# A change to a kernel

A Trainium2 kernel in raw Bass. Each change is traced through the code before it is run; then its result is given, and at the end why.

## The inputs

From the reference program:

~~~python
D_MODEL = 1024
BATCH = 1
SEQ = 256
DEPTH = 2
GRID_W = 64
CTX_LEN = 256
N_MIXERS = 2
EXPAND = 2
D_INNER = EXPAND * D_MODEL
HG_HEAD_DIM = 128
HG_HEADS = D_INNER // HG_HEAD_DIM
HG_CHUNK = 32
N_HG_LAYERS = (DEPTH + 1) // 2
MLA_NOPE_DIM = 128
MLA_ROPE_DIM = 64
MLA_V_DIM = 128
MLA_HEADS = D_INNER // MLA_V_DIM
MLA_Q_RANK = D_MODEL // 4
MLA_KV_RANK = D_MODEL // 8
MLA_SCALE = (MLA_NOPE_DIM + MLA_ROPE_DIM) ** -0.5
N_MLA_LAYERS = DEPTH // 2
ROPE_THETA = 10000.0
ROPE_AXIS_DIM = MLA_ROPE_DIM // 2
Q_BLOCK = 128
NORM_EPS = 1e-6
N_Q_HEADS = 8
N_KV_HEADS = 2
HEAD_DIM = 64
Q_PER_KV = N_Q_HEADS // N_KV_HEADS
ATTN_WIDTH = N_Q_HEADS * HEAD_DIM
KV_WIDTH = N_KV_HEADS * HEAD_DIM
WINDOW = 128
BLOCK = 128
ROPE_BASE = 10000.0
POOL_GROUPS = 4
POOL_GROUP_DIM = 64
POOL_WIDTH = POOL_GROUPS * POOL_GROUP_DIM
POOL_WINDOWS = (2, 4, 8, 16)
FOURIER_GROUPS = 4
FOURIER_GROUP_DIM = 64
FOURIER_WIDTH = FOURIER_GROUPS * FOURIER_GROUP_DIM
N_BRANCHES = 3
D_FF = 2816
def setup_inputs(seed=0):
    out = dict(first_inputs(seed))
    for name, value in second_inputs(seed + 1).items():
        if name != "x":
            out[name + "_2"] = value
    return out
def setup_inputs(seed=0):
    import zlib
    import numpy as np
    out = dict(_drawn_inputs(seed))
    spreads = {}
    factors = {'mla_qa_norm': 2.774,
     'ctx_2': 4.292,
     'norm_mix_2': 8.0,
     'norm_ffn_2': 8.0,
     'attn_sink_2': 8.0,
     'pool_scale_2': 8.0}
    for name, (base, spread) in spreads.items():
        noise = np.random.default_rng([zlib.crc32(name.encode()), seed]).standard_normal(out[name].shape)
        drawn = base * np.exp(spread * noise) if base else spread * noise
        out[name] = __import__('jax').numpy.asarray(drawn.astype(out[name].dtype))
    for name, factor in factors.items():
        out[name] = (out[name] * factor).astype(out[name].dtype)
    return out
~~~

## The kernel

This version passes the check below. Parts that the changes do not touch are left out, as marked.

~~~python
import concourse.bass as bass
from concourse import mybir
from contextlib import ExitStack, contextmanager
import numpy as np
D = 1024
KT = D // 128
CTX = 256
LAT = 256
T = CTX + LAT
NG = T // 128
EPS = 1e-6
HG_HEADS = 16
PAIRS = HG_HEADS // 2
# ... lines 14 to 104 left out
def build(nc, w, const, out):
# ... lines 106 to 109 left out
    with ctx:
# ... lines 111 to 279 left out
        ring.stage("hg_in", 5, 2048, PAIRS, [1] * 5)
# ... lines 281 to 283 left out
        ring.stage("mla_b", 2, 1280, PAIRS // 2, [5, 5])
# ... lines 285 to 357 left out
        def mod_tiles(i, s):
            if isinstance(i, int) and i == 0:
                return ("ada_w", 0, 2) if s == 0 else ("ada_w", 1, 0)
            if isinstance(i, int) and i == PAIRS - 1:
# ... lines 362 to 431 left out
        def _(sp):
# ... lines 433 to 469 left out
            with sp.Fori(1, PAIRS - 2) as i:
# ... lines 471 to 473 left out
            hg_turn_loads(PAIRS - 2)
            sp.wait_ge(strips_used, (PAIRS - 2) * 5 + (hg_first + 5))
            mod_load(PAIRS - 1, 0)
            hg_turn_loads(PAIRS - 1, True)
            sp.wait_ge(strips_used, (PAIRS - 1) * 5 + (hg_first + 4))
# ... lines 479 to 532 left out
        def ada_group_tensor(pe, t):
            for j in range(4):
# ... lines 535 to 546 left out
                elif j == 1:
# ... lines 548 to 550 left out
        def hg_mods_tensor(pe, i, idx):
# ... lines 552 to 561 left out
            elif idx in (3, 7):
# ... lines 563 to 603 left out
        def hg_project_tensor(pe, i, idx):
# ... lines 605 to 614 left out
            elif idx in (2, 3, 4, 5):
                pe.wait_ge(act_freed, idx - 1)
            elif idx >= 6:
# ... lines 618 to 842 left out
        def mla_pairs_tensor(pe):
# ... lines 844 to 846 left out
            def pair(p, j, t, more):
# ... lines 848 to 857 left out
                if more:
                    mla_project_tensor(pe, p + 1, 1 - j, t + j)
                for n, c in enumerate(C_ORDER):
                    if n == 2 and more:
# ... lines 862 to 871 left out
                if more:
# ... lines 873 to 879 left out
            with pe.Fori(0, PAIRS // 2 - 1) as t:
                for j in range(2):
                    pair(t * 2 + j, j, t, True)
            pair(PAIRS - 2, 0, PAIRS // 2 - 1, True)
            pair(PAIRS - 1, 1, PAIRS // 2 - 1, False)
# ... lines 885 to 893 left out
        def att_scores_tensor(pe, l, u):
# ... lines 895 to 899 left out
            elif u == 1:
# ... lines 901 to 1244 left out
        def _(pe):
# ... lines 1246 to 1271 left out
            def hg_turn_all(i):
                for idx in range(10):
                    if idx < 8:
                        hg_seven_tensor(pe, i, idx)
                    else:
                        hg_project_tensor(pe, i, idx)
                    if idx in (7, 9):
                        pe.wait_ge(mod_ready, i * 2 + (3 if idx == 7 else 4))
                    hg_core_after(pe, i - 1, idx)
                    hg_mods_tensor(pe, i, idx)
            with pe.Fori(1, PAIRS - 1) as i:
                hg_turn_all(i)
            hg_turn_all(PAIRS - 1)
            pe.wait_ge(act_freed, PAIRS * 6)
# ... lines 1286 to 1299 left out
            for idx, count in enumerate((4, 4, 4, 4, 2, 0, 2, 2, 0, EARLY)):
                hg_core_after(pe, PAIRS - 1, idx)
# ... lines 1302 to 1317 left out
            for l in range(2):
                n, c0 = T - CTX * l, CTX * l
                in_tensor(pe, l)
                attend_tensor(pe, l, lambda: spectra_tensor(pe, l))
                branches_tensor(pe, l)
                merge_tensor(pe, l)
                out_tensor(pe, l)
                up_tensor(pe, l)
                down_tensor(pe, l)
            norm_tensor(pe, "final_b", lambda k: hT[:, k, 128:256], ones, 128)
            final_tensor(pe, "_b")
        def hg_project_scalar(act, i, idx):
            wait_projected(act, i, idx)
            bank = ps[:, idx % 2, :]
            m = idx % 2
            first_turn = isinstance(i, int) and i == 0
            if idx < 4:
                d = 1 - idx // 2
                if idx == 0 and not first_turn:
                    act.wait_ge(unpacked, i)
                    act.wait_ge(moved, i)
                S.activation(f_st[:, d, m * T:m * T + T], bank, ACT.Sigmoid)
                S.activation(k_st[:, d, m * T:m * T + T], bank, ACT.Sigmoid, scale=-1.0).then_inc(act_freed, 1)
            elif idx < 8:
                if idx >= 6:
                    act.wait_ge(dve_freed, i * 4 + idx - 5)
                elif idx == 4 and not first_turn:
                    act.wait_ge(o_ready, raised(i * 2 - 2))
                S.activation(sg[:, m, :], bank, ACT.Sigmoid).then_inc(sig_ready, 1)
            else:
                S.activation(v_st[:, 2 * m:2 * m + 2, :], bank, ACT.Copy).then_inc(act_freed, 1)
        hg_whole = (f_st[:, 1, :], z_hg, q_st, f_st[:, 0, :])
        def hg_part(j, at, n):
            return hg_whole[j][:, at:at + n]
        def hg_one_scalar(act, i, j):
            act.wait_ge(one_full, nth(i, j))
            if j == 0:
                act.wait_ge(o_full, raised(i * 2 - 2))
                act.wait_ge(unpacked, i)
                act.wait_ge(moved, i)
            else:
                act.wait_ge(whole_ready, nth(i, j - 1))
            S.activation(P1_hg, ps[:, 0, 0:256], ACT.Copy).then_inc(one_kept, 1)
        def hg_seven_scalar(act, i, j):
            act.wait_ge(seven_full, nth(i, j))
            S.activation(P57_hg[:, 256:512], ps[:, 1, 256:512], ACT.Copy).then_inc(seven_kept, 1)
        def hg_two_scalar(act, i, j):
            act.wait_ge(two_full, nth(i, j))
            if j == 2:
                act.wait_ge(lv_full, i * 16 - 14)
            S.activation(hg_part(j, 0, 256), ps[:, 0, 0:256], ACT.Copy).then_inc(two_kept, 1)
        def hg_five_scalar(act, i, j):
            act.wait_ge(five_full, nth(i, j))
            S.activation(P57_hg[:, 0:256], ps[:, 1, 0:256], ACT.Copy).then_inc(five_kept, 1)
        def hg_signed_scalar(act, i, j):
            act.wait_ge(whole_ready, nth(i, j))
            if j in (0, 3):
                S.activation(k_st[:, 1 - j // 3, :], hg_whole[j], ACT.Sigmoid, scale=-1.0).then_inc(act_freed, 1)
                act.wait_ge(act_freed, i * 6 + (2 * (j // 3) + 1))
                S.activation(hg_whole[j], hg_whole[j], ACT.Sigmoid).then_inc(act_freed, 1)
                return
            if j == 1:
                act.wait_ge(o_ready, raised(i * 2 - 2))
            for m in range(2):
                if j == 2:
                    act.wait_ge(dve_freed, i * 4 + (m + 1))
                S.activation(sg[:, m, :], hg_part(j, m * T, T), ACT.Sigmoid).then_inc(sig_ready, 1)
        def hg_keys_scalar(act, i, term):
            if term == 1:
                act.wait_ge(unpacked, i + 1)
            else:
                act.wait_ge(merged, i * LEVELS + term - 1)
            h = 1 << (term - 1)
            S.activation(view(K_c, (2 * h, PC // (2 * h)), (h, 2), (1, h)), comb(Kw, h), ACT.Copy).then_inc(kc_ready, 1)
        def hg_mods_scalar(act, i, idx):
            if idx in (3, 7):
                s_ = idx // 4
                mod_keep_scalar(act, mod_number(i, s_), mod_bank(s_), mod_used, i * 4 + (2 * s_ + 2))
        def hg_turn_scalar(act, i):
            for n in range(4):
# ... lines 1398 to 1407 stand in the diff
        hg_root = (root, rstd)
        def post_scalar(act, name, first, sq, lo):
            def src(k):
                act.wait_ge(y_kept, first[k])
                return hT[:, k, lo:lo + 256]
            norm_scalar(act, name, src, lambda k: sq[:, k, :], 256, at=lo)
        def hg_close_scalar(act):
            for j in range(4):
                wait_strip(act, "hg_out", j, 0)
                S.activation(hT[:, j, :], ps[:, j, :], ACT.Copy).then_inc(y_kept, 1)
            for h in range(2):
                cols = slice(h * 256, h * 256 + 256)
                part = "_ab"[0] + "ab"[h]
                for j in range(4):
                    if h == 0:
                        act.wait_ge(half_full, j + 1)
                    else:
                        wait_strip(act, "hg_out", j, 1)
                    S.activation(hT[:, 4 + j, cols], ps[:, 4 - 4 * h + j, 0:256], ACT.Copy).then_inc(y_kept, 1)
                post_scalar(act, "hg_post" + part, [k + 1 + (4 * h if k >= 4 else 0) for k in range(8)], y_sq[:, :, cols], h * 256)
                def src(k):
                    act.wait_ge(x_added, 8 * h + k + 1)
                    return xT[:, k, cols]
                norm_scalar(act, "mla_pre" + part, src, lambda k: hT[:, k, cols], 256, at=h * 256)
                modulate_part_scalar(act, "mla_pre", part, mod_a[1], cols, h)
        def mla_close_scalar(act):
            def keep(t):
                for j in range(4):
                    wait_strip(act, "mla_out", j, t)
                    S.activation(hT[:, 4 * t + j, CTX:T], ps[:, 4 * t + j, 0:LAT], ACT.Copy).then_inc(y_kept, 1)
            keep(0)
            def ctx2(k):
                act.wait_ge(x_copied, KT + k // 2 + 1)
                return xT[:, k, 0:CTX]
            norm_scalar(act, "mix0_a", ctx2, lambda k: hT[:, k, 0:CTX], CTX)
            modulate_part_scalar(act, "mix0", "_a", mod_b[0][:, 0:8, :], slice(0, CTX), 0)
            keep(1)
            post_scalar(act, "mla_post", [12 + k + 1 for k in range(8)], z_sq, CTX)
            def src(k):
                act.wait_ge(x_added, 16 + k + 1)
                return xT[:, k, CTX:T]
            norm_scalar(act, "mix0_b", src, lambda k: hT[:, k, CTX:T], LAT, at=CTX)
            modulate_part_scalar(act, "mix0", "_b", mod_b[0][:, 0:8, :], slice(CTX, T), 1)
        def mla_scalar(act):
            with act.Fori(0, 2) as t:
                for j in range(4):
                    wait_strip(act, "mla_z", j, t)
                    act.wait_ge(z_kept, raised(t * 4 + max(j - 1, 0)))
                    S.activation(sgm[:, j % 2, :], ps[:, 3 + j % 2, :], ACT.Sigmoid).then_inc(z_signed, 1)
            act.wait_ge(in_dve_kept, 2)
            norm_scalar(act, "qa", lambda k: qa[:, k, :], lambda k: sqm[:, k * LAT:k * LAT + LAT], LAT)
            norm_scalar(act, "kva", lambda k: kva, lambda k: sqm[:, 2 * LAT:2 * LAT + T], T)
            def query_keep(p):
                act.wait_ge(mp_full, p * 5 + 1)
                S.activation(qn.rearrange("p h t -> p (h t)"), ps[:, 4, :], ACT.Copy).then_inc(mp_act_kept, 1)
            def keys_keep(p):
                for hd in range(2):
                    act.wait_ge(mp_full, p * 5 + 3 + hd)
                    S.activation(kn[:, hd, :], ps[:, 6 + hd, :], ACT.Copy).then_inc(mp_act_kept, 1)
            def pair(p, more):
                for n, c in enumerate(C_ORDER):
                    if n == 2 and more:
                        query_keep(p + 1)
                    act.wait_ge(s_max, p * 4 + n + 1)
                    S.activation(Pm[:, c, :], ps[:, c, :], ACT.Exp, scale=MLA_SCALE, bias=stm[:, c, 1:2],
                                 accum_out=stm[:, c, 2:3]).then_inc(s_exp, 1)
                if more:
                    keys_keep(p + 1)
                for n, c in enumerate(C_ORDER):
                    hd, qg = divmod(c, 2)
                    act.wait_ge(pt_full, p * 4 + n + 1)
                    S.activation(PTm[:, hd, :, qg * 128:qg * 128 + 128],
                                 ps[:, 2 + n % 2, :].rearrange("p (g q) -> p g q", g=NG), ACT.Copy).then_inc(pt_kept, 1)
            query_keep(0)
            keys_keep(0)
            with act.Fori(0, PAIRS // 2 - 1) as t:
                for j in range(2):
                    pair(t * 2 + j, True)
            pair(PAIRS - 2, True)
            pair(PAIRS - 1, False)
# ... lines 1488 to 1509 left out
                    S.activation(sc[:, u % 2, h2, k0:k0 + nk], ps[:, att_banks(u) + h2, k0:k0 + nk], ACT.Exp, scale=ATT_SCALE,
                                 bias=stb[:, u % 2, 1, c:c + 1], accum_out=stb[:, u % 2, 3, c:c + 1])
                S.activation(stb[:, u % 2, 2, 0:n], stb[:, u % 2, 2, 0:n], ACT.Exp).then_inc(s_exp, 1)
            def heads_out(j):
                act.wait_ge(pv_full, b["pv"] + (j + 1) * (3 - l))
                S.activation(brT[:, j, CTX * l:T], ps[:, att_out(j), CTX * l:T], ACT.Copy).then_inc(pv_kept, 1)
            exps(0)
            for u, (j, g) in enumerate(units):
                if u + 1 < len(units):
                    exps(u + 1)
                act.wait_ge(pt_full, b["ptf"] + 2 * u + 1)
                if u:
                    act.wait_ge(pv_full, b["pv"] + u)
                S.activation(PTb[:, 0, :], ps[:, 6, :], ACT.Copy).then_inc(pt_kept, 1)
                if u % 2 == 0:
                    act.wait_ge(pt_full, b["ptf"] + 2 * u + 2)
                    S.activation(PTb[:, 1, :], ps[:, 1, :], ACT.Copy).then_inc(k_turned, 1)
                if u and units[u - 1][0] < j:
                    heads_out(j - 1)
            heads_out(3)
        def branches_scalar(act, l):
            b = base(l)
            ns = 2 - l
            def four(ct):
                act.wait_ge(br_full, b["br"] + (3 * ns + 2 if ct == 0 else 4 * ns + 4))
                S.activation(brT[:, 6 + ct, l * 256:T], ps[:, (7, 4)[ct], l * 256:T], ACT.Copy).then_inc(br_act_kept, 1)
            four(0)
            for gp in range(2):
                act.wait_ge(br_full, b["br"] + 3 * ns + 2 + gp + 1)
                S.activation(brT[:, 4 + gp, l * 256:T], ps[:, (3, 6)[gp], l * 256:T], ACT.Identity,
                             scale=vecs[:, PSC + 2 * l + gp:PSC + 2 * l + gp + 1]).then_inc(br_act_kept, 1)
            four(1)
        def merge_scalar(act, l):
            n = T - CTX * l
            with act.Fori(0, 4) as t:
                for m in range(2):
                    act.wait_ge(mg_read, raised(t * 2 + (m + 8 * l)))
                    for j in range(3):
                        wait_merge(act, l, t, m, j)
                        S.activation(gts[:, j, 0:n], ps[:, j, 0:n], ACT.Sigmoid).then_inc(gates_ready, 1)
        def tap(l, k, f, part):
            at_ = f + CONV + (l * 3 + k) * 44 + part * FT
            return vecs[:, at_:at_ + 1]
        def up_scalar(act, l):
            n = T - CTX * l
            def gate(f):
                act.wait_ge(conv_ready, FT * l + f + 1)
                S.activation(sgf[:, f % 2, 0:n], acc[:, f % 2 * 2 + 1, 0:n], ACT.Sigmoid).then_inc(sf_ready, 1)
            for f in range(FT):
                act.wait_ge(strips_used, ring.stages[f"up{l}"]["first"] + f + 1)
                S.activation(P1_up[:, 0:n // 2], up_region(f, "P1", n // 2), ACT.Copy).then_inc(p1_kept, 1)
                act.wait_ge(c_ready, FT * l + f + 1)
                if f >= 2:
                    act.wait_ge(hid_ready, raised(FT * l + f - 1))
                for part in range(2):
                    S.activation(acc[:, f % 2 * 2 + part, 0:n], C_up[f % 2][:, part, 0:n], ACT.Identity,
                                 scale=tap(l, 1, f, part)).then_inc(tap_ready, 1)
                if f:
                    gate(f - 1)
            gate(FT - 1)
        @block.scalar
        def _(act):
            for rows, src in VSRC[0::2]:
                tile_, r0, r1 = rows
                act.dma_start(v_in[tile_][r0:r1, :], src).then_inc(vec_loaded, 16)
            act.dma_start(sink, bass.AP(w["attn_sink_2"].tensor, 0, [[0, 128], [1, 16]])).then_inc(vec_loaded, 16)
            def first_rows():
                mod_keep_scalar(act, 0, ps[:, 4, :], strips_used, ring.stages["ada0"]["first"] + 4)
            def conditions():
                act.wait_ge(vec_ready, 1)
                S.activation(sil, vecs[:, 0:32], ACT.Sigmoid).then_inc(sig_c, 1)
            def x_column(k):
                act.wait_ge(x_copied, k + 1)
                return xT[:, k, :]
            xcol = lambda k: xT[:, k, :]
            norm_scalar(act, "hg_pre", x_column, lambda k: hT[:, k, :], T, conditions)
            first_rows()
            mod_keep_scalar(act, 1, ps[:, 5, :], ada1_summed, 1)
            modulate_scalar(act, "hg_pre", mod_a[0], (0, 1))
            act.wait_ge(vec_loaded, 16 * N_VEC)
# ... lines 1590 to 1603 stand in the diff
                        hg_keys_scalar(act, i - 1, idx + 1)
                    hg_mods_scalar(act, i, idx)
                    if idx < 8 and idx % 2 == 0:
                        if j:
                            hg_signed_scalar(act, i, j - 1)
                        hg_two_scalar(act, i, j)
                    if idx == 7:
# ... lines 1611 to 1623 stand in the diff
            mla_close_scalar(act)
            def x_ready(l, name, part, cols):
                def src(k):
                    act.wait_ge(x_added, x_part(l, name, part, k))
                    return xT[:, k, cols]
                return src
            for l in range(2):
                c0 = CTX * l
                if l == 1:
                    for c, part in enumerate(("_a", "_b")):
                        cols = slice(c * 256, c * 256 + 256)
                        norm_scalar(act, "mix1" + part, x_ready(0, "down", part, cols), lambda k: hT[:, k, cols], 256, at=c * 256)
                        modulate_part_scalar(act, "mix1", part, mod_b[1][:, 0:8, :], cols, c)
                in_scalar(act, l)
                attend_scalar(act, l)
                branches_scalar(act, l)
                merge_scalar(act, l)
                for c, (part, lo, hi) in enumerate(halves(l)):
                    cols = slice(c0 + lo, c0 + hi)
                    norm_scalar(act, f"ffn{l}{part}", x_ready(l, "out", part, cols), lambda k: hT[:, k, lo:hi], hi - lo, at=lo)
                    modulate_part_scalar(act, f"ffn{l}", part, mod_b[l][:, 24:32, :], cols, c if l == 0 else 1)
                up_scalar(act, l)
            for g, (part, lo, hi) in enumerate(halves(1)):
                norm_scalar(act, "final" + part, x_ready(1, "down", part, slice(CTX + lo, CTX + hi)), lambda k: hT[:, k, lo:hi], 128, at=lo)
                for k in range(8):
                    act.wait_ge(normed, sq_base["final" + part] + k + 1)
                    S.activation(hT[:, k, lo:hi], hT[:, k, lo:hi], ACT.Identity, scale=vecs[:, FINAL + k:FINAL + k + 1]).then_inc(h_ready, 1)
                act.wait_ge(o_turned, 2 * g + 2)
                S.activation(o_out[:, g, 512:1024], ps[:, (6, 2)[g] + 1, :], ACT.Copy).then_inc(out_copied, 1)
        def hg_unpack_vector(dve, st, i):
            first = isinstance(i, int) and i == 0
            if not first:
                dve.wait_ge(o_full, raised(i * 2))
            dve.wait_ge(act_freed, i * 6 + 4)
            dve.wait_ge(dve_freed, i * 4 + 4)
            V.tensor_tensor(view(Qw, (PC, 2), (1, PC)), view(q_st, (0, 2), (1, PC)), f_st, ALU.mult)
            V.tensor_copy(Kw[:, 0:PC], k_st[:, 1, :])
            V.tensor_copy(Kw[:, PC:2 * PC], k_st[:, 0, :])
            if not first:
                dve.wait_ge(ms_full, i * 2)
            V.tensor_tensor(k_sum, k_st[:, 0, :], k_st[:, 1, :], ALU.add).then_inc(unpacked, 1)
        def hg_scores_vector(dve, st, i, term):
            src = [ps[:, LV[b], :].rearrange("p (u t) -> p u t", u=4) for b in range(2)]
            dst = [A_w[:, 4 * b:4 * b + 4, :] for b in range(2)]
            if term == 0:
                for b in range(2):
                    dve.wait_ge(lv_full, i * 16 + b + 1)
                    V.tensor_copy(dst[b], src[b]).then_inc(lv_free, 1)
                return
            h = 1 << (term - 1)
            n = PC // (2 * h)
            if term == 1:
                dve.wait_ge(moved, i + 1)
            dve.wait_ge(kc_ready, i * LEVELS + term)
            V.tensor_tensor(comb(Kw, h), comb(Kw, h), view(Tw, (2 * h, n), (-PC - h, 2), (0, h), at=PC + h), ALU.mult)
            dve.wait_ge(lv_full, i * 16 + 2 * term + 2)
            V.tensor_tensor(comb(Qw, h), comb(Qw, h), view(Tw, (2 * h, n), (PC - h, 2), (0, h), at=h), ALU.mult).then_inc(merged, 1)
            for b in range(2):
                mask = view(masks_i, (0, 4), (1, 128), at=(term - 1) * 128)
                V.copy_predicated(dst[b], mask, src[b]).then_inc(lv_free, 1)
            dve.wait_ge(merged, i * LEVELS + term)
            st.link(V.tensor_tensor(view(Tw, (PC, 2), (2 * h, n)), view(Tw, (PC, 2), (2 * h, n)),
                                    view(Tw, (PC, 2), (2 * h, n), at=h), ALU.mult))
        def hg_states_vector(dve, st, i):
            for s in range(3):
                dve.wait_ge(st_full, i * 3 + s + 1)
                for hd in range(2):
                    for d in range(2):
                        src = ps[:, STB[s], (hd * 2 + d) * 128:(hd * 2 + d) * 128 + 128]
                        dst = St[:, d, hd, s, :]
                        if s == 0:
                            ins = V.tensor_copy(dst, src)
                        else:
                            tot = Tw[:, d * PC + (hd * 4 + CHAIN[d][s]) * 128:][:, 0:1]
                            ins = V.scalar_tensor_tensor(dst, St[:, d, hd, s - 1, :], tot, src, ALU.mult, ALU.add)
                if s < 2:
                    st.link(ins)
                else:
                    ins.then_inc(st_ready, 1)
        def hg_turned_vector(dve):
# ... lines 1704 to 1779 left out
        def mla_vector(dve, st):
# ... lines 1781 to 1810 left out
            def pair(p, j, t, more):
# ... lines 1812 to 1815 left out
                if more:
# ... lines 1817 to 1821 left out
                if more:
# ... lines 1823 to 1830 left out
            with st.loop(0, PAIRS // 2 - 1, 2 * 9) as t:
                for j in range(2):
                    pair(t * 2 + j, j, t, True)
            pair(PAIRS - 2, 0, PAIRS // 2 - 1, True)
            pair(PAIRS - 1, 1, PAIRS // 2 - 1, False)
# ... lines 1836 to 2021 left out
        def _(dve):
# ... lines 2023 to 2057 left out
            def core(i, gates, first=False, more=True):
# ... lines 2059 to 2078 left out
                if gates:
                    if more:
# ... lines 2081 to 2083 left out
            with st.loop(2, PAIRS - 1, LEVELS + 16) as i:
                core(i - 1, True)
            core(PAIRS - 2, True, more=False)
            core(PAIRS - 1, False)
            for hd in range(2):
                hg_root_vector(dve, PAIRS - 1, hd)
            hg_read_vector(dve, st, PAIRS - 1)
# ... lines 2091 to 2151 left out
        def _(pool):
# ... lines 2153 to 2155 left out
            with pool.Fori(1, PAIRS) as i:
# ... lines 2157 to 2165 left out
            pool.wait_ge(o_ready, raised(2 * PAIRS))
# ... lines 2167 to 2264 left out
~~~

## The check

Each version is built for the chip and then run in the instruction-level simulator with its race detector on. The run must end, and the outputs must be finite and agree with the reference within bounds. A version can fail by a data race, a semaphore race, a deadlock, NaN or inf, wrong values, a read of memory that it has not written, or a refusal by the build. The simulator fills memory that was never written with NaN and refuses most reads of bytes that still belong to an earlier tile.

## Change 1, to the kernel above

~~~diff
--- before.py
+++ after.py
@@ -1398,10 +1398,11 @@
                 act.wait_ge(kt_full, i * 4 + n + 1)
                 d, half = divmod(n, 2)
                 S.activation(kTw[:, d, half * 4:half * 4 + 4, :], ps[:, KTB[n % 2], :], ACT.Copy).then_inc(kt_free, 1)
-        def hg_mean_scalar(act, i):
+        def hg_square_scalar(act, i):
             for hd in range(2):
                 act.wait_ge(o_full, raised(i * 2 + hd + 1))
                 S.activation(o_sq[:, hd, :], ps[:, OB[hd], :], ACT.Square).then_inc(o_squared, 1)
+        def hg_mean_scalar(act, i):
             for hd in range(2):
                 act.wait_ge(ms_full, i * 2 + hd + 1)
                 S.activation(hg_root[hd], ps[:, MSB[hd], :], ACT.Sqrt, bias=eps, scale=8.0).then_inc(rt_ready, 1)
@@ -1590,14 +1591,14 @@
             for idx in range(10):
                 hg_mods_scalar(act, 0, idx)
                 hg_project_scalar(act, 0, idx)
-            def hg_turn_all(i):
+            def hg_turn_all(i, more=True):
                 for idx in range(10):
                     j = idx // 2
                     if idx >= 8:
                         hg_project_scalar(act, i, idx)
                     elif idx % 2:
                         hg_five_scalar(act, i, j)
-                    else:
+                    elif idx:
                         hg_one_scalar(act, i, j)
                         hg_seven_scalar(act, i, j)
                     if idx < LEVELS:
@@ -1611,13 +1612,20 @@
                         act.wait_ge(dve_freed, i * 4 + 2)
                         hg_turn_scalar(act, i - 1)
                         hg_signed_scalar(act, i, 3)
+                hg_square_scalar(act, i - 1)
+                if more:
+                    hg_one_scalar(act, i + 1, 0)
+                    hg_seven_scalar(act, i + 1, 0)
                 hg_mean_scalar(act, i - 1)
+            hg_one_scalar(act, 1, 0)
+            hg_seven_scalar(act, 1, 0)
             with act.Fori(1, PAIRS - 1) as i:
                 hg_turn_all(i)
-            hg_turn_all(PAIRS - 1)
+            hg_turn_all(PAIRS - 1, False)
             for term in range(1, LEVELS + 1):
                 hg_keys_scalar(act, PAIRS - 1, term)
             hg_turn_scalar(act, PAIRS - 1)
+            hg_square_scalar(act, PAIRS - 1)
             hg_mean_scalar(act, PAIRS - 1)
             hg_close_scalar(act)
             mla_scalar(act)
~~~

### Trace

1. Hunks in diff order.
 - `hg_mean_scalar` is split. The Square half (reads `ps[:, OB[hd], :]`, writes `o_sq`, raises `o_squared`) becomes `hg_square_scalar`. The Sqrt half (reads `ps[:, MSB[hd], :]`, writes `root`/`rstd`, raises `rt_ready`) keeps the old name.
 - `hg_turn_all` gains `more=True`. At idx 0 it no longer calls `hg_one_scalar` and `hg_seven_scalar`.
 - The turn's end becomes square(i-1), then one(i+1,0) and seven(i+1,0) if `more`, then mean(i-1). These touch `P1_hg`, `P57_hg[:, 256:512]`, banks 0 and 1, `one_kept` and `seven_kept`.
 - one(1,0) and seven(1,0) are added before the loop. The last turn passes False. The tail calls square and then mean for `PAIRS - 1`.

2. Call counts, PAIRS = 8. Before, one(i,0) ran at idx 0 of turns 1 to 7, 7 calls. After, it runs once ahead for i = 1. Fori(1, 7) then covers turns 1 to 6 and issues i+1 = 2 to 7, and turn 7 issues none. That is 7 calls again, in ascending order. seven(·,0) matches. `elif idx:` keeps idx 2, 4 and 6 as before, and idx 0 falls through to keys, mods and `hg_two_scalar(act, i, 0)`. No increment is lost or doubled.

3. Square and mean counts. Turn i squares pair i-1, i = 1 to 7, giving pairs 0 to 6; the tail squares pair 7. Mean covers the same pairs. These instructions raise `o_squared` and `rt_ready` 16 times each, as before. The tail order is square then mean, identical to the old body.

4. The new ACT order around a boundary, turn 1 to turn 2: square(0), one(2,0), seven(2,0), mean(0), keys(1,1), mods(2,0), two(2,0). The old order was square(0), mean(0), one(2,0), seven(2,0), keys(1,1). So only the pair of Sqrts moved, behind two copies. ACT is a strict FIFO, so every wait in one(2,0) now blocks mean(0).

5. Does one(2,0) wait for something that needs `rt_ready` of pair 0? With i = 2, j = 0 its waits are `one_full >= nth(2, 0)`, `o_full >= raised(2)`, `unpacked >= 2` and `moved >= 2`.
 - `o_full`: square(0) has already waited `raised(0 + 1 + 1) = raised(2)`. Met.
 - `unpacked >= 2` comes from `hg_unpack_vector(1)`. It needs `o_full >= raised(2)`, `act_freed >= 10`, `dve_freed >= 8` and `ms_full >= 2`.

6. `act_freed >= 10`: turn 0 gives 4 (idx 0 to 3) plus 2 (idx 8, 9) = 6. In turn 1, signed(0) gives 2, signed(3) at idx 7 gives 2, total 10, reached before idx 8. `dve_freed >= 8` follows use of the gates signalled by signed(1) and signed(2), both earlier on ACT. `ms_full >= 2` needs the ones-matmul over `o_sq` of pair 0, whose producer is square(0). Square(0) stands ahead of one(2,0) after the split. Had the whole mean been moved, this wait would have closed a cycle; the split avoids it.

7. Can DVE be held in root(0) before unpack(1)? `hg_root_vector` is fed by `rt_ready`, and the order inside `core` is left out. The printed unpack carries its own `dve.wait_ge(ms_full, i * 2)` and `o_full` wait. Both would be redundant had DVE already consumed `rt_ready` for that pair, since Sqrt itself waits `ms_full`. This suggests unpack(i) precedes root(i-1), but does not prove it.

8. `moved >= 2` is raised in code that is left out, possibly by Pool, whose loop over i is not printed either. If that producer waited for `o_ready` of pair 0 before its move for pair 1, a cycle would form: o_ready, root(0), `rt_ready`, mean(0), one(2,0), `moved`. The printed facts are `dve.wait_ge(moved, i + 1)` at score term 1 and `pool.wait_ge(o_ready, raised(2 * PAIRS))` only after Pool's loop. Nothing printed puts an `o_ready` wait before the move.

9. `one_full` and `seven_full`: PE's turn 2 begins with `hg_seven_tensor(pe, 2, 0)` ahead of `hg_core_after(pe, 1, 0)`. It needs banks 0 and 1 free, released by the v copies at idx 8 and 9 through `act_freed`, both before square(0). The body is left out; no printed line makes it wait on `rt_ready`.

10. Does the earlier write of `P1_hg` or `P57_hg` hit a live buffer? Formerly ACT had seen `ms_full >= 2` before it. If either aliased `o_sq`, PE's reading ms matmul must be done. The copy still follows `unpacked >= 2`, raised by the `k_sum` instruction issued after DVE's `ms_full >= 2` wait. That chain restores the order. seven(2,0) is behind the same wait on the ACT queue.

11. Could `root` or `rstd` alias `P1_hg`? In the old order P1 of pair 2 could be written right after Sqrt with no wait on DVE's reading of root, so such an alias would already have raced. Swapping the two writes exposes nothing new here.

12. MSB banks. The Sqrt reads of `ps[:, MSB[hd], :]` now come later, and `one_kept`/`seven_kept` for pair i+1 no longer imply them done. If PE's next write to those banks leaned on `one_kept`, it would race. The guards in `hg_core_after` are left out. `rt_ready` is raised by the reading instruction and `kc_ready` of keys(i,1) still follows mean(i-1) on ACT, so either guard still holds. Reads of OB stay where they were.

13. `root`/`rstd` WAR against DVE's root of the previous pair: keys(i-1,·) and the signed gates (`o_ready >= raised(2i-2)` at j = 1) are all before the turn's end. For turn 2, `o_ready >= raised(2)` covers pair 0's roots before mean(1) writes. Unchanged.

14. First call with plain ints: one(1,0) waits `o_full >= raised(0)`, `unpacked >= 1` and `moved >= 1`. The old first trip waited for the same values at the same queue position, right after turn 0's idx 9. unpack(0) skips its `o_full` and `ms_full` waits by `first`. Operands, dtypes and shapes are untouched.

15. Weighing. No certain fault appears. The riskiest access is one(i+1,0) ahead of mean(i-1); its `unpacked` wait is satisfiable because square now precedes it, and that same wait orders the `P1_hg` write after the ms matmuls. What remains is a cycle through `moved` or the unprinted DVE order, or a PE guard on the MSB banks that relied on `one_kept`. The forecast is a pass.

Verdict before the run: it passes the check (chance of passing: 73 in 100).

### Result

The version passed the check. It also gave the right result on a Trainium2 chip.

## Why change 1 passed

A near version deadlocked:

~~~text
DeadlockException: Deadlock detected!
simulate(): machine quiescent with 11 timeline(s) still parked — deadlock:
  Core 0: PE waits for ACT, ACT waits for PE.
  The program has branches, so an instruction said to be still to come may never run.
  Core 0: PE is stuck at I-1605 (Matmult, kernel.py:707): o_squared (Sem154) is 0 and must be >= 1. ACT I-7154 (Activation, kernel.py:1404) would add 1, but comes 5 instructions after I-12468, where ACT is stuck; 5 more instructions would add to it.
[cut]
~~~

From that version to this one:

~~~diff
--- before.py
+++ after.py
@@ -1399,8 +1399,9 @@
                 d, half = divmod(n, 2)
                 S.activation(kTw[:, d, half * 4:half * 4 + 4, :], ps[:, KTB[n % 2], :], ACT.Copy).then_inc(kt_free, 1)
-        def hg_mean_scalar(act, i):
+        def hg_square_scalar(act, i):
             for hd in range(2):
                 act.wait_ge(o_full, raised(i * 2 + hd + 1))
                 S.activation(o_sq[:, hd, :], ps[:, OB[hd], :], ACT.Square).then_inc(o_squared, 1)
+        def hg_mean_scalar(act, i):
             for hd in range(2):
                 act.wait_ge(ms_full, i * 2 + hd + 1)
@@ -1612,4 +1613,5 @@
                         hg_turn_scalar(act, i - 1)
                         hg_signed_scalar(act, i, 3)
+                hg_square_scalar(act, i - 1)
                 if more:
                     hg_one_scalar(act, i + 1, 0)
@@ -1624,4 +1626,5 @@
                 hg_keys_scalar(act, PAIRS - 1, term)
             hg_turn_scalar(act, PAIRS - 1)
+            hg_square_scalar(act, PAIRS - 1)
             hg_mean_scalar(act, PAIRS - 1)
             hg_close_scalar(act)
~~~

The easiest place to break was the early `hg_one_scalar(act, i + 1, 0)`, because every wait in it blocks all later work on the in-order ACT queue. `hg_square_scalar(act, i - 1)` now stands before it. The Squares that raise `o_squared` are therefore issued before ACT waits for the next pair.

The near version lacks that line, and both Squares sit in `hg_mean_scalar`, behind the early copies. Its message has PE at a Matmult needing `o_squared` >= 1 while it is 0, which points to pair 0. ACT I-7154, the Square, comes 5 instructions after the stuck one.

ACT waits for PE, so the parked wait is likely `act.wait_ge(one_full, nth(i, j))` for pair 2. In the printed PE code, `hg_core_after(pe, i - 1, idx)` in turn 1 belongs to pair 0. PE reaches pair 2 only in the next turn, so neither side moves.

A second dependency points the same way. `unpacked` for the next pair needs `dve.wait_ge(ms_full, i * 2)`, and that likely needs the squares as well.

The Sqrts may stay behind the copies: the pass shows that nothing the copies wait for depends on them. The deciding rule is ACT's strict FIFO, from the Trainium skill's TensorE page; the code and the message supply the cycle.

The trace in hindsight. Step 6 decided it: square(0) must precede one(2,0). It closed the cycle through `unpacked` and `ms_full`, a real dependency but a later wait. The message has ACT waiting for PE, while `unpacked` is raised by DVE, so the near version likely parked on `one_full`, the first wait. Step 9 tested `one_full` only against `rt_ready`, not `o_squared`.

Steps 7, 8, 9 and 12 rested on left-out lines. Step 11's "would already have raced" was a guess, since the DVE order is not printed. The pass settles the doubts about a cycle through `moved`, the DVE order and a guard on the MSB banks, as far as the check sees. The chip run separately gave the right result.

To carry over. When a wait for the next iteration is hoisted on a strict FIFO engine, check that every increment its producers need from the current iteration is issued ahead of it, starting with the first wait of the hoisted block and the order in which the producing engine works.
